# A change to a kernel

A Trainium2 kernel in Tile. Each change is traced through the code before it is run; then its result is given, and at the end why.

## The inputs

From the reference program:

~~~python
D_MODEL = 1024
BATCH = 1
SEQ = 1024
DEPTH = 1
RMS_EPS = 1e-6
SSD_D_INNER = 2 * D_MODEL
SSD_HEADDIM = 64
SSD_N_HEADS = SSD_D_INNER // SSD_HEADDIM
SSD_N_GROUPS = 4
SSD_D_STATE = 128
SSD_CONV = 4
SSD_CHUNK = 128
SSD_CONV_DIM = SSD_D_INNER + 2 * SSD_N_GROUPS * SSD_D_STATE
MLSTM_N_HEADS = 4
MLSTM_D_V = 2 * D_MODEL
MLSTM_D_QK = D_MODEL
MLSTM_HEAD_V = MLSTM_D_V // MLSTM_N_HEADS
MLSTM_HEAD_QK = MLSTM_D_QK // MLSTM_N_HEADS
MLSTM_CONV = 4
MLSTM_CHUNK = 128
D_FF = -(-(8 * D_MODEL) // (3 * 256)) * 256
IN_SPLITS = (SSD_D_INNER,
             SSD_CONV_DIM,
             SSD_N_HEADS,
             2 * MLSTM_D_QK,
             MLSTM_D_V,
             MLSTM_D_V,
             2 * MLSTM_N_HEADS,
             2 * D_MODEL)
D_IN_PROJ = sum(IN_SPLITS)
kernel_name = "hybrid_ssd_mlstm_gated_adaln_block"
_first_inputs = setup_inputs
_narrow_inputs = setup_inputs
~~~

The reference program's inputs, by name, type and shape:

~~~text
x: float32 [1, 1024, 1024]
c: float32 [1, 1024]
w_ada: float32 [1, 1024, 6144]
b_ada: float32 [1, 6144]
w_in: float32 [1, 1024, 13352]
ssd_conv_w: float32 [1, 4, 3072]
ssd_conv_b: float32 [1, 3072]
ssd_dt_bias: float32 [1, 32]
ssd_a_log: float32 [1, 32]
ssd_d: float32 [1, 32]
ssd_norm_w: float32 [1, 2048]
mlstm_conv_w: float32 [1, 4, 2048]
mlstm_conv_b: float32 [1, 2048]
mlstm_if_bias: float32 [1, 8]
mlstm_norm_w: float32 [1, 2048]
w_branch_ssd: float32 [1, 2048, 1024]
w_branch_mlstm: float32 [1, 2048, 1024]
w_out: float32 [1, 1024, 1024]
w_ffn_in: float32 [1, 1024, 5632]
w_ffn_out: float32 [1, 2816, 1024]
final_norm_w: float32 [1024]
~~~

## The kernel

This version passes the check below. Parts that the changes do not touch are left out, as marked.

~~~python
from contextlib import ExitStack
from itertools import chain
import concourse.bass as bass
import concourse.tile as tile
from concourse import mybir
from concourse.masks import make_identity
from concourse._compat import with_exitstack
F32 = mybir.dt.float32
F32R = mybir.dt.float32r
AF = mybir.ActivationFunctionType
ALU = mybir.AluOpType
ADD, SUB, MUL, MAX, MIN = ALU.add, ALU.subtract, ALU.mult, ALU.max, ALU.min
P = 128
S = 1024
D = 1024
KD = 8
NCH = 8
L = 128
FF = 2816
NFF = FF // P
EPS = 1e-6
# ... lines 22 to 28 stand in the diff
OFF_Q, OFF_K, OFF_V, OFF_O, OFF_IF, OFF_G = 5152, 6176, 7200, 9248, 11296, 11304
@with_exitstack
def hybrid_layer(ctx: ExitStack, tc: tile.TileContext, a: dict, out: bass.AP, dbg=None):
    nc = tc.nc
    V, A, G, T, Q = nc.vector, nc.scalar, nc.gpsimd, nc.tensor, nc.sync
    x_in = a["x"][0]
# ... lines 35 to 41 stand in the diff
    def mm_bank():
        return pm.tile([P, 512], F32, name="mm")
    def sc_bank():
        return pc.tile([P, 512], F32, name="sc")
# ... lines 46 to 52 stand in the diff
        return slice(hf * 512, hf * 512 + 512)
    acs_d = tc.dram_tile([32, S], F32, name="acs_d")
    ea_d = tc.dram_tile([32, S], F32, name="ea_d")
    md_d = tc.dram_tile([NCH, 4, 2, L], F32, name="md_d")
    sp_d = tc.dram_tile([2, 4, NCH], F32, name="sp_d")
    y_d = [tc.dram_tile([512, S], F32, name=f"y_d{i}") for i in range(4)]
    u_d = [tc.dram_tile([512, S], F32, name=f"u_d{i}") for i in range(4)]
    tg_d = tc.dram_tile([4096, S], F32, name="tg_d")
    gr_d = tc.dram_tile([2, D], F32, name="gr_d")
    x1_d = tc.dram_tile([S, D], F32, name="x1_d")
# ... lines 63 to 70 left out
    G.affine_select(out=mask01, in_=mask01, pattern=[[1, P]], compare_op=ALU.is_ge, fill=0.0, base=0, channel_multiplier=-1)
    maskn = cp.tile([P, P], F32, name="maskn")
    V.memset(maskn, 0.0)
    G.affine_select(out=maskn, in_=maskn, pattern=[[1, P]], compare_op=ALU.is_ge, fill=-1e30, base=0, channel_multiplier=-1)
    pk0, pk1, pk2 = (cp.tile([P, n], F32, name=f"pk{n}") for n in (56, 120, 112))
    def pack(dst, rows):
        pr = raw_tile()
        r0 = 0
        for src, n in rows:
            Q.dma_start(pr[r0:r0 + n, 0:P], src)
            r0 += n
        ps = sc_bank()
        T.transpose(ps[:, :r0], pr[:r0, 0:P], ident[:r0, :r0])
        V.tensor_copy(dst, ps[:, :r0])
# ... lines 85 to 88 left out
    cact = cp.tile([P, KD], F32, name="cact")
    cth = cp.tile([P, KD], F32, name="cth")
    A.activation(cth, pk0[:, 48:56], AF.Tanh, scale=0.5)
    V.scalar_tensor_tensor(cact, cth, 1.0, pk0[:, 48:56], ADD, MUL)
    V.tensor_scalar(cact, cact, 0.5, None, MUL)
    def split(raw):
        wh = wp.tile([P, 1024], F32R, name="wh", bufs=NWH)
        wl = wp.tile([P, 1024], F32R, name="wl", bufs=NWL)
        A.copy(wh, raw)
        V.tensor_tensor(wl, raw, f(wh), SUB)
        return wh, wl
    def k8(t):
        return t.rearrange("p (k n) -> p k n", n=P)
    def wload(src):
        raw = raw_tile()
# ... lines 104 to 115 stand in the diff
        Q.dma_start(k8(raw), w_ada[:, i * D + k * P:i * D + (k + 1) * P].rearrange("(k p) n -> p k n", p=P))
        if w:
            G.tensor_tensor(k8(raw), k8(raw), cact.unsqueeze(2).broadcast_to([P, KD, P]), MUL)
        else:
            for q in range(KD):
                A.activation(k8(raw)[:, q], k8(raw)[:, q], AF.Copy, scale=cact[:, q:q + 1])
        red = tz_tile("red")[:, 0:P]
        V.tensor_reduce(red, raw.rearrange("p (k n) -> p n k", n=P), mybir.AxisListType.X, ADD)
        ps = sc_bank()
        T.matmul(ps[:, 0:1], lhsT=red, rhs=ones[:, 0:1], start=True, stop=True)
        V.scalar_tensor_tensor(mod[:, w, k:k + 1], ps[:, 0:1], plus, b_ada[:, i * 8 + k:i * 8 + k + 1], ADD, ADD)
    def mod_steps(i, finish, slot):
        for hf in range(2):
            acc = ap.tile([P, 512], F32, name="acc", bufs=1)
            for k2 in range(KD // 2):
                raw = raw_tile().rearrange("p (k n) -> p k n", k=2)
                Q.dma_start(raw, w_ada[k2 * 256:(k2 + 1) * 256, i * D + hf * 512:i * D + hf * 512 + 512].rearrange("(k p) n -> p k n", p=P))
                for k in (0, 1):
                    if k2 + k == 0:
                        V.tensor_scalar(acc, raw[:, 0], cact[:, 0:1], None, MUL)
                    else:
                        V.scalar_tensor_tensor(acc, raw[:, k], cact[:, 2 * k2 + k:2 * k2 + k + 1], acc, MUL, ADD)
# ... lines 138 to 140 left out
    def mod_cols(acc, i, hf, w):
        ps = mm_bank()
        for j in range(4):
            T.matmul(ps[:, j:j + 1], lhsT=acc[:, j * P:(j + 1) * P], rhs=ones[:, 0:1], start=True, stop=True)
        V.scalar_tensor_tensor(mod[:, w, 4 * hf:4 * hf + 4], ps[:, :4], float(w - 2), b_ada[:, i * 8 + 4 * hf:i * 8 + 4 * hf + 4], ADD, ADD)
    def mod_row(acc, i, hf, w):
        row = tz_tile("mrow")[0:1]
        Q.dma_start(row, a["b_ada"][:, i * D + hf * 512:i * D + hf * 512 + 512])
        ps = mm_bank()
        T.matmul(ps[0:1, :], lhsT=ones[:, 0:1], rhs=acc, start=True, stop=True)
        V.tensor_tensor(row, ps[0:1, :], row, ADD)
        Q.dma_start(gr_d[w:w + 1, halves(hf)], row)
    def rms_scale(dst, ss, n):
        V.tensor_scalar(dst, ss, 1.0 / n, EPS, MUL, ADD)
        G.tensor_tensor(dst, dst, mhalf[:, :dst.shape[1]], ALU.pow)
    def to_feat(src, bank, k, w, b, hf):
        for t in range(4):
            T.transpose(bank[:, t * P:(t + 1) * P], src[t][:, k * P:(k + 1) * P], ident)
        A.activation(hf, bank, AF.Identity, scale=mod[:, w, k:k + 1], bias=mod[:, b, k:k + 1])
    def pair_of(hf, hh, hl, e=V):
        V.tensor_copy(hh, hf)
# ... lines 162 to 170 stand in the diff
    NG = 40
    raw = raw_tile()
    for c0, src, n in ((0, OFF_DT, 32), (32, OFF_IF, 8)):
        Q.dma_start(k8(raw)[:, :, c0:c0 + n], w_in[:, src:src + n].rearrange("(k p) n -> p k n", p=P))
    wgh = ap.tile([P, KD, NG], F32R, name="wgh", tag="t2b", bufs=2)
    wgl = ap.tile([P, KD, NG], F32R, name="wgl", tag="t2b", bufs=2)
    V.tensor_copy(wgh, k8(raw)[:, :, 0:NG])
    V.tensor_tensor(wgl, k8(raw)[:, :, 0:NG], f(wgh), SUB)
# ... lines 179 to 181 left out
    ss = cp.tile([P, 8], F32, name="ss")
    rs = cp.tile([P, 8], F32, name="rs")
    xt = []
    for t in range(8):
        xx = xf("xx")
        Q.dma_start(xx, x_in[t * P:(t + 1) * P, :])
        junk = crt("junk")
        A.activation(junk, xx, AF.Square, accum_out=ss[:, t:t + 1])
        rms_scale(rs[:, t:t + 1], ss[:, t:t + 1], D)
# ... lines 191 to 195 left out
    for k in range(KD):
# ... lines 197 to 201 left out
        for hf in range(2):
            fx = sc4("hf")[:, 0:512]
            to_feat(xt[4 * hf:4 * hf + 4], mm_bank(), k, 1, 0, fx)
            pair_of(fx, hh[:, halves(hf)], hl[:, halves(hf)], (V, G)[hf])
        for ps, (wh, wl), m in ((psg, wg, NG), (psb, wB, P)):
            for hf in range(2):
                for n, (ww, xx) in enumerate(((wh, hh), (wh, hl), (wl, hh))):
                    T.matmul(ps[:m, hf], lhsT=ww[:, k, :m], rhs=xx[:, halves(hf)], start=k == 0 and n == 0, stop=k == KD - 1 and n == 2)
# ... lines 210 to 216 left out
    cb_s = pk1[:, 96:120]
    cw_m = pk2[:, 0:64].rearrange("p (k t) -> p k t", k=4)
    cb_m = pk2[:, 64:80]
    nw_s = pk2[:, 80:96]
    nw_m = pk2[:, 96:112]
    dskip = cp.tile([P, 16], F32, name="dskip")
    db = raw_tile()[:, 0:32]
    Q.dma_start(db, a["ssd_d"].broadcast_to([P, 32]))
# ... lines 225 to 231 stand in the diff
            ps = mm_bank()
            n = 0
            for k in range(KD):
                hh, hl = hT[k]
                for ww, xx in ((wh, hh), (wh, hl), (wl, hh)):
                    T.matmul(ps, lhsT=ww[:, k, :], rhs=xx[:, halves(hf)], start=n == 0, stop=n == 23)
                    n += 1
            epi(hf, ps)
        next(later, None)
    def conv_tile(col, cw, cb, ti, pre=None):
        dst = xf("xf")
        cr = crt("cr")
        def epi(hf, ps):
            A.copy(cr[:, halves(hf)], ps)
            A.activation(dst[:, halves(hf)], ps, AF.Identity, scale=cw[:, 3, ti:ti + 1], bias=cb[:, ti:ti + 1])
        if pre is None:
# ... lines 248 to 251 left out
        for sh in (1, 2, 3):
            V.scalar_tensor_tensor(dst[:, sh:], cr[:, :S - sh], cw[:, 3 - sh, ti:ti + 1], dst[:, sh:], MUL, ADD)
        A.activation(cr, dst, AF.Tanh)
        V.scalar_tensor_tensor(dst, cr, 1.0, dst, ADD, MUL)
        return dst
    def gate_tile(j):
        def epi(hf, ps):
            tg = tz_tile("tz")
            A.activation(tg, ps, AF.Tanh, scale=0.5)
# ... lines 261 to 266 stand in the diff
        return ap.tile([P, NCH, NG], F32, name=name, tag=tag, bufs=NXF if tag == "xf" else 2)
    bias = cp.tile([NG, 1], F32, name="bias")
    Q.dma_start(bias[0:32], a["ssd_dt_bias"].rearrange("o h -> h o"))
    Q.dma_start(bias[32:40], a["mlstm_if_bias"].rearrange("o h -> h o"))
    fac = cp.tile([P, NG], F32, name="fac")
    Q.dma_start(fac[:, 0:32], a["ssd_a_log"].broadcast_to([P, 32]))
    A.activation(fac[:, 0:32], fac[:, 0:32], AF.Exp)
    V.memset(fac[:, 32:NG], 1.0)
    V.tensor_scalar(fac, fac, -1.0, None, MUL)
    g0 = sc4("g0")[0:NG]
    A.activation(g0, psg[:NG].rearrange("p two n -> p (two n)"), AF.Identity, bias=bias)
    ps = sc_bank()
    for c in range(NCH):
        T.transpose(ps[:, c * 64:c * 64 + NG], chv(g0)[:, c, :], ident[:NG, :NG])
    gt, e0, z0, q0 = g320("xf", "gt"), g320("t2c", "e0"), g320("t2c", "z0"), g320("xf", "q0")
# ... lines 282 to 285 left out
    A.activation(e0, gt, AF.Abs)
    A.activation(e0, e0, AF.Exp, scale=-1.0)
# ... lines 288 to 301 left out
    T.matmul(pcum, lhsT=mask01, rhs=flat(e0), start=True, stop=True)
    T.matmul(ptot, lhsT=ones, rhs=flat(e0), start=True, stop=True)
# ... lines 304 to 313 left out
    arow, erow = (ap.tile([P, 1024], F32, name=n, tag="t4", bufs=2)[0:32] for n in ("arow", "erow"))
# ... lines 315 to 328 left out
    mloc, mnew, min_, spr, gm, gl = (sm[:, i, :] for i in range(6))
# ... lines 330 to 355 left out
    A.activation(em_t, em_t, AF.Exp, scale=-1.0)
# ... lines 357 to 361 left out
    def ssd_bc(g):
        b = conv_tile(OFF_B + P * g, cw_s, cb_s, 16 + g, pre=psb if g == 0 else None)
        cc = conv_tile(OFF_C + P * g, cw_s, cb_s, 20 + g)
        cbm, bt = xf("cbm"), xf("bt")
        for q in range(2):
            ps = sc_bank()
            for c in range(4):
                sl = slice((4 * q + c) * L, (4 * q + c + 1) * L)
# ... lines 370 to 373 left out
            for c in range(4):
                sl = slice((4 * q + c) * L, (4 * q + c + 1) * L)
# ... lines 376 to 378 left out
    def ssd_pair(g, j, grp):
        cc, cbm, bt = grp
        r = 4 * g + j
        h0 = 2 * r
# ... lines 383 to 411 left out
        st = sc4("st")
# ... lines 413 to 418 left out
        for q in range(2):
# ... lines 420 to 424 left out
            for c in range(c0, 4):
                ch = 4 * q + c
                T.matmul(yy[:, 1, c * L:(c + 1) * L], lhsT=st[:, (ch - 1) * L:ch * L], rhs=cc[:, ch * L:(ch + 1) * L], start=True, stop=True)
            lo, hi = q * 512 + c0 * L, (q + 1) * 512
            V.tensor_tensor(Y[:, lo:hi], yy[:, 1, c0 * L:512], ebs[q][:, c0 * L:512], MUL)
            V.tensor_tensor(Y[:, lo:hi], yy[:, 0, c0 * L:512], Y[:, lo:hi], ADD)
            if q == 0:
                A.copy(Y[:, 0:L], yy[:, 0, 0:L])
        V.scalar_tensor_tensor(Y, xs, dskip[:, r:r + 1], Y, MUL, ADD)
        if r not in ZLATE:
            z_gate(r, Y)
        else:
            Q.dma_start(u_d[g][j * P:(j + 1) * P, :], Y)
    def z_gate(r, Y=None):
        dst = u_d[r // 4][(r % 4) * P:(r % 4 + 1) * P, :]
        if Y is None:
            Y = ld("Yz")
            Q.dma_start(Y, dst)
        def epi(hf, ps):
            sl = halves(hf)
            tz = tz_tile("tz")
            A.activation(tz, ps, AF.Tanh, scale=0.5)
# ... lines 447 to 452 stand in the diff
        else:
            for q in range(2):
                sq = tz_tile("sq")
                A.activation(sq, Y[:, halves(q)], AF.Square)
                G.tensor_tensor(sqacc[:, halves(q)], sqacc[:, halves(q)], sq, ADD)
    def ml_q(h):
        return [conv_tile(OFF_Q + 256 * h + P * j, cw_m, cb_m, 2 * h + j) for j in range(2)]
    def ml_k(h):
        return [conv_tile(OFF_K + 256 * h + P * j, cw_m, cb_m, 8 + 2 * h + j) for j in range(2)]
    def ml_v(h):
        vt = [xf("vt") for _ in range(4)]
        for u in range(2):
            col = OFF_V + 512 * h + 256 * u
            ws = []
            for kh in range(2):
                raw = raw_tile()
                Q.dma_start(raw.rearrange("p (k n) -> p k n", n=256), w_in[kh * 512:kh * 512 + 512, col:col + 256].rearrange("(k p) n -> p k n", p=P))
                ws.append([w.rearrange("p (k n) -> p k n", n=256) for w in split(raw)])
            for i in range(4):
                ps = mm_bank().rearrange("p (c n) -> p c n", c=2)
                for c in range(2):
                    sl = slice((2 * i + c) * L, (2 * i + c + 1) * L)
                    lo, hi = (0, 1, 2, 3), (4, 5, 6, 7)
                    if i + c == 0:
                        order = ((0, 0, lo), (1, 0, lo), (0, 1, lo), (0, 0, hi), (1, 0, hi), (0, 1, hi))
                    else:
                        order = ((0, 1, lo), (0, 1, hi), (0, 0, lo), (1, 0, lo), (0, 0, hi), (1, 0, hi))
                    ops = [(x_, w_, k) for x_, w_, ks in order for k in ks]
                    for n, (x_, w_, k) in enumerate(ops):
                        T.matmul(ps[:, c], lhsT=hT[k][x_][:, sl], rhs=ws[k // 4][w_][:, k % 4], start=n == 0, stop=n == 23)
# ... lines 483 to 488 stand in the diff
        V.memset(f(vhl[:, 0, 512:514]), 1.0)
        V.memset(f(vhl[:, 1, 512:514]), 0.0)
    VC = ((0, 256), (256, 514))
    def ml_scan(h, q, k, v):
        C = ap.tile([P, 2, 514], F32, name="C")
        CH = CL = None
        for c in range(NCH):
            sl = slice(c * L, (c + 1) * L)
            md = ap.tile([P, 2, L], F32, name="md", bufs=2)
            Q.dma_start(md, md_d[c, h, :, :].unsqueeze(0).broadcast_to([P, 2, L]))
            sps = sc_bank()
            for j in range(2):
                T.matmul(sps[:, 0:L], lhsT=k[j][:, sl], rhs=q[j][:, sl], start=j == 0, stop=j == 1)
            Dm = ap.tile([P, L], F32, name="Dm", tag="t05", bufs=2)
            V.scalar_tensor_tensor(Dm, md[:, 0, :], lib_t[:, c, h:h + 1], maskn, ADD, MIN)
# ... lines 504 to 507 left out
            V.tensor_tensor(sc[:, 1], Dm, f(sc[:, 0]), SUB)
            vps = v[c // 2][:, halves(c % 2)]
# ... lines 510 to 530 left out
            if c < NCH - 1:
# ... lines 532 to 534 left out
                kw = ap.tile([P, 2, 256], F32R, name="kw", tag="t2c", bufs=2)
# ... lines 536 to 539 left out
                for j in range(2):
                    cps = n2_bank()
                    js = slice(j * P, (j + 1) * P)
# ... lines 543 to 564 left out
            A.activation(ht.rearrange("p (i n) -> p i n", i=2), num[:, :, 0:256], AF.Copy, scale=sm4[:, 4:5])
            hps = sc_bank()
            for j in range(4):
                T.transpose(hps[:, j * P:(j + 1) * P], ht[:, j * P:(j + 1) * P], ident)
            if c % 2 == 0:
                yb = sc4("yb").rearrange("p (j l) -> p j l", j=4)
            A.copy(yb[:, :, (c % 2) * L:(c % 2 + 1) * L], hps.rearrange("p (j l) -> p j l", l=L))
            if c % 2 == 1:
                G.dma_start(y_d[h].rearrange("(j p) l -> p j l", p=P)[:, :, (c - 1) * L:(c + 1) * L], yb)
    gates = list(range(32))
    def gp(n):
        for _ in range(n):
            if gates:
                gate_tile(gates.pop(0))
    grp = ssd_bc(0)
    gp(2)
    for g in range(4):
        for j in range(4):
            ssd_pair(g, j, grp)
            if j == 1:
# ... lines 585 to 590 stand in the diff
        rb = sqacc
        ps = mm_bank()
        for c in range(8):
            T.matmul(ps[:, c:c + 1], lhsT=sqacc[:, c * P:(c + 1) * P], rhs=ones[:, 0:1], start=True, stop=True)
        V.tensor_scalar(rcol, ps[:, 0:8], 0.25 / 2048.0, EPS, MUL, ADD)
        G.tensor_tensor(rcol, rcol, mhalf, ALU.pow)
        V.tensor_scalar(rcol, rcol, 0.25, None, MUL)
        for c4 in range(2):
            ps = mm_bank()
            for c in range(4):
                dg = ap.tile([P, P], F32, name="dg", tag="t05", bufs=2)
                V.tensor_scalar(dg, ident, rcol[:, c4 * 4 + c:c4 * 4 + c + 1], None, MUL)
                T.matmul(ps[:, c * P:(c + 1) * P], lhsT=ones, rhs=dg, start=True, stop=True)
            A.copy(rb[:, c4 * 512:c4 * 512 + 512], ps)
        return rb
    zl = list(ZLATE)
    for h in range(4):
        ml_scan(h, q, k, v)
        if h < 3:
            q = ml_q(h + 1)
        for _ in range(GZ[h]):
            z_gate(zl.pop(0))
        if not zl:
            gp(GP[h] - NLAST)
            rb = ssd_rms()
        else:
# ... lines 617 to 817 stand in the diff
def kernel(**inputs):
    import numpy as _np
    import concourse.bacc as _bacc
    from concourse.bass_utils import run_bass_kernel_spmd as _run
    nc = _bacc.Bacc("TRN2", target_bir_lowering=False, num_devices=1)
    arrays, aps = {}, {}
    for name in _INS:
        v = _np.ascontiguousarray(inputs[name])
        arrays[f"in_{name}_dram"] = v
        aps[name] = nc.dram_tensor(f"in_{name}_dram", v.shape, mybir.dt.from_np(v.dtype), kind="ExternalInput").ap()
    out = nc.dram_tensor("out_0_dram", (1, S, D), F32, kind="ExternalOutput").ap()
# ... lines 829 to 832 left out
~~~

## The check

Each version is built for the chip and then run in the instruction-level simulator with its race detector on. The run must end, and the outputs must be finite and agree with the reference within bounds. A version can fail by a data race, a semaphore race, a deadlock, NaN or inf, wrong values, a read of memory that it has not written, or a refusal by the build. The simulator fills memory that was never written with NaN and refuses most reads of bytes that still belong to an earlier tile. Tile gives a tile its slot at its first write; tiles of one tag take their slots in the order in which the code first writes them, while other ready work may be reordered; a deadlock over slots is found when the kernel is built.

## Change 1, to the kernel above

~~~diff
--- before.py
+++ after.py
@@ -22,7 +22,6 @@
 NXF, NCR, NSC, NLD, NRAW, NWH, NWL = 10, 2, 2, 2, 2, 3, 2
 GP = (10, 9, 6, 5)
 NLAST = 3
-NB1 = 13
 ZLATE = (1, 2, 3, 5, 6, 11, 13, 14, 15)
 GZ = (3, 0, 1, 5)
 OFF_Z, OFF_X, OFF_B, OFF_C, OFF_DT = 0, 2048, 4096, 4608, 5120
@@ -35,7 +34,9 @@
     w_in = a["w_in"][0]
     w_ada = a["w_ada"][0]
     cp = ctx.enter_context(tc.tile_pool(name="const", bufs=1))
-    wp = ctx.enter_context(tc.tile_pool(name="weights", bufs=2))
+    ctxW = ExitStack()
+    wp = ctxW.enter_context(tc.tile_pool(name="weights", bufs=2))
+    wr = ctxW.enter_context(tc.tile_pool(name="raw", bufs=2, side="right"))
     pm = ctx.enter_context(tc.tile_pool(name="ps_mm", bufs=2, space=bass.MemoryType.PSUM))
     pc = ctx.enter_context(tc.tile_pool(name="ps_sc", bufs=2, space=bass.MemoryType.PSUM))
     pn = ctx.enter_context(tc.tile_pool(name="ps_n2", bufs=2, space=bass.MemoryType.PSUM))
@@ -46,7 +47,7 @@
     def n2_bank():
         return pn.tile([P, 2, 512], F32, name="n2")
     def raw_tile():
-        return wp.tile([P, 1024], F32, name="raw", bufs=NRAW)
+        return wr.tile([P, 1024], F32, name="raw", bufs=NRAW)
     def f(ap):
         return ap.bitcast(F32)
     def halves(hf):
@@ -104,12 +105,39 @@
         Q.dma_start(k8(raw), src.rearrange("(k p) n -> p k n", p=P))
         wh, wl = split(raw)
         return k8(wh), k8(wl)
-    def wrow(src, gate=None):
+    def wrow(src):
         raw = raw_tile()
         Q.dma_start(raw, src)
-        if gate is not None:
-            G.tensor_tensor(raw, raw, gate, MUL)
         return split(raw)
+    FA = {"A11": 0, "A12": 1, "A22": 2, "S2": 3, "S3": 4, "S4": 5, "S1": 6}
+    fac_d = {n: tc.dram_tile([kk, 7, P, 2, 512], F32, name=f"fac_{n}") for n, kk in (("ssd", 8), ("ml", 8), ("out", 4), ("ffn", 11))}
+    def prep_steps(name, w_d, rawf, pairf):
+        fd = fac_d[name]
+        n = fd.shape[0]
+        def put(r, kk, p0, cnt):
+            wh, wl = pairf()
+            m = cnt * 512
+            A.copy(wh[:, 0:m], r[:, 0:m])
+            V.tensor_tensor(wl[:, 0:m], r[:, 0:m], f(wh[:, 0:m]), SUB)
+            for t, w in enumerate((wh, wl)):
+                G.dma_start(fd[kk, p0:p0 + cnt, :, t, :].rearrange("f p n -> p f n"), f(w[:, 0:m]).rearrange("p (f n) -> p f n", n=512))
+        for kk in range(n):
+            r0, r1 = rawf(), rawf()
+            Q.dma_start(r0, w_d[kk * P:(kk + 1) * P, :])
+            Q.dma_start(r1, w_d[(kk + n) * P:(kk + n + 1) * P, :])
+            put(r0, kk, FA["A11"], 1)
+            yield
+            put(r1, kk, FA["A12"], 2)
+            a11, a21, a12, a22 = r0[:, 0:512], r0[:, 512:], r1[:, 0:512], r1[:, 512:]
+            V.tensor_tensor(a22, a21, a22, ADD)
+            V.tensor_tensor(a21, a11, a21, SUB)
+            V.tensor_tensor(a11, a22, a11, SUB)
+            V.tensor_tensor(a12, a12, a11, SUB)
+            yield
+            put(r0, kk, FA["S2"], 2)
+            yield
+            put(r1, kk, FA["S4"], 2)
+            yield
     mod = cp.tile([P, 4, KD], F32, name="mod")
     def mod_slice(i, w, plus, k):
         raw = raw_tile() if w else ap.tile([P, 1024], F32, name="modraw", tag="t4", bufs=2)
@@ -162,9 +190,10 @@
         e.tensor_tensor(hl, hf, f(hh), SUB)
     ctxA, ctxB = ExitStack(), ExitStack()
     hp = ctxA.enter_context(tc.tile_pool(name="hT", bufs=1))
+    tzp = ctxA.enter_context(tc.tile_pool(name="tz", bufs=2, side="right"))
     ap = ctxB.enter_context(tc.tile_pool(name="phA", bufs=1, side="right"))
     def tz_tile(name):
-        return hp.tile([P, 512], F32, name=name, tag="tz", bufs=2)
+        return tzp.tile([P, 512], F32, name=name, tag="tz", bufs=2)
     def tagged(tag, bufs):
         return lambda name: ap.tile([P, 1024], F32, name=name, tag=tag, bufs=bufs)
     xf, crt, sc4, ld = tagged("xf", NXF), tagged("cr", NCR), tagged("sc4", NSC), tagged("ld", NLD)
@@ -225,7 +254,7 @@
     dbv = db.rearrange("p (j two) -> p j two", two=2)
     V.tensor_copy(dskip[0:64], dbv[0:64, :, 0])
     V.tensor_copy(dskip[64:128], dbv[64:128, :, 1])
-    later = iter(())
+    later, preps = iter(()), iter(())
     def gemm(src, epi, w=None):
         wh, wl = w if w is not None else wload(src)
         for hf in range(2):
@@ -261,6 +290,8 @@
             G.dma_start(tg_d[j * P:(j + 1) * P, halves(hf)], tg)
         col = OFF_G + j * P if j < 16 else OFF_O + (j - 16) * P
         gemm(w_in[:, col:col + P], epi)
+        for _ in range(2):
+            next(preps, None)
     def chv(t):
         return t.rearrange("p (c l) -> p c l", l=L)
     def g320(tag, name):
@@ -447,6 +478,8 @@
             V.scalar_tensor_tensor(tz, tz, 1.0, ps, ADD, MUL)
             G.tensor_tensor(Y[:, sl], Y[:, sl], tz, MUL)
         gemm(w_in[:, OFF_Z + r * P:OFF_Z + (r + 1) * P], epi)
+        for _ in range(2):
+            next(preps, None)
         Q.dma_start(dst, Y)
         if r == 0:
             A.activation(sqacc, Y, AF.Square)
@@ -483,6 +516,8 @@
                 A.copy(vt[i].rearrange("p (c n) -> p c n", c=2)[:, :, u * 256:u * 256 + 256], ps)
                 if i % 2:
                     next(later, None)
+                else:
+                    next(preps, None)
         return vt
     vhls = [ap.tile([P, 2, 514], F32R, name=f"vhl{i}") for i in range(2)]
     for vhl in vhls:
@@ -585,6 +620,10 @@
                 nxt = ssd_bc(g + 1) if g < 3 else None
         grp = nxt
     later = chain(mod_steps(2, mod_row, 0), mod_steps(3, mod_cols, 2), mod_steps(4, mod_cols, 3), mod_steps(5, mod_row, 1))
+    def phase_a_pair():
+        return [ap.tile([P, 1024], F32R, name=n, tag="cr", bufs=NCR) for n in ("fh", "fl")]
+    preps = chain(*(prep_steps(n, w, lambda: ld("fr"), phase_a_pair) for n, w in
+                    (("ssd", a["w_branch_ssd"][0]), ("ml", a["w_branch_mlstm"][0]), ("out", a["w_out"][0]))))
     q, k, v = ml_q(0), ml_k(0), ml_v(0)
     def ssd_rms():
         rcol = cp.tile([P, 8], F32, name="rcol")
@@ -617,201 +656,401 @@
             gp(GP[h])
         if h < 3:
             k, v = ml_k(h + 1), ml_v(h + 1)
-    for _ in later:
+    for _ in chain(later, preps):
         pass
     ctxB.close()
-    bp = ctx.enter_context(tc.tile_pool(name="phB", bufs=1, side="right", reuse_waits="tile"))
     gp(32)
     ctxA.close()
-    b2 = ctx.enter_context(tc.tile_pool(name="phC", bufs=1, reuse_waits="tile"))
-    def pair(name, tag, bufs):
-        return bp.tile([P, 2, 512], F32R, name=name, tag=tag, bufs=bufs)
-    def full(name, tag, bufs):
-        return bp.tile([P, 1024], F32, name=name, tag=tag, bufs=bufs)
-    def small(name, tag="m2", bufs=4):
-        return bp.tile([P, 512], F32, name=name, tag=tag, bufs=bufs)
-    def act_pair(name, j):
-        if j < NB1:
-            return pair(name, "b1", NB1)
-        return b2.tile([P, 2, 512], F32R, name=name, tag="b2", bufs=NFF - NB1)
-    def h2_tile(name, dt=F32R):
-        return b2.tile([P, 2, 512], dt, name=name, tag="h2", bufs=KD)
-    gb = [None]
-    def gate_row(i):
-        gb[0] = full("gb", "gb", 1)
-        Q.dma_start(gb[0], gr_d[i:i + 1, :].broadcast_to([P, D]))
-    ssb = bp.tile([P, 2, 4, 8], F32, name="ssb")
-    def kouter(nk, load, mm):
-        for k in range(nk - 2):
-            w = load(k)
-            for i in range(8):
-                mm(i, w, k == 0, False)
-        w2 = [load(nk - 2), load(nk - 1)]
-        for i in range(8):
-            mm(i, w2[0], False, False)
-            mm(i, w2[1], False, True)
-    def residual(yt, ss, src, bk, ahead=None):
-        for nh in range(2):
-            ns = halves(nh)
-            sq = small("xr")
-            if ahead is None:
-                xr = sq
-                Q.dma_start(xr, src[:, ns])
+    def pool(stack, name, side=None):
+        kw = {"side": side} if side else {}
+        return stack.enter_context(tc.tile_pool(name=name, bufs=1, reuse_waits="tile", **kw))
+    half = [None]
+    def n2_half():
+        if half[0] is None:
+            half[0] = n2_bank()
+            return half[0][:, 0, :]
+        b, half[0] = half[0][:, 1, :], None
+        return b
+    def banks4(odd):
+        return [n2_half() for _ in range(4)] if odd else [mm_bank(), mm_bank(), sc_bank(), sc_bank()]
+    def split_pair(t, pl, name, tag, bufs):
+        m = pl.tile([P, 2, 512], F32R, name=name, tag=tag, bufs=bufs)
+        A.copy(m[:, 0], t)
+        V.tensor_tensor(m[:, 1], t, f(m[:, 0]), SUB)
+        return m
+    L_, H_ = halves(0), halves(1)
+    def strassen(name, b0, b1, order, sink, wq, nw, tq, nt, tmp, rows=False, odd=0):
+        fd = fac_d[name]
+        n = fd.shape[0]
+        B0, B1 = {}, {}
+        def t0(k):
+            if k not in B0:
+                B0[k] = b0(k)
+            return B0[k]
+        def t1(k):
+            if k not in B1:
+                B1[k] = b1(k)
+            return B1[k]
+        def tok(p, k):
+            if p == 6:
+                t2 = tmp()
+                V.tensor_tensor(t2, t1(k)[:, H_], t0(k)[:, L_], SUB)
+                m = split_pair(t2, tq, "tf", "tf", nt)
+                V.tensor_tensor(t1(k)[:, L_], t1(k)[:, L_], t2, SUB)
+                return m
+            src = {1: lambda: t0(k)[:, L_], 2: lambda: t1(k)[:, L_], 3: lambda: t1(k)[:, H_], 4: lambda: t1(k)[:, L_],
+                   5: lambda: t0(k)[:, L_], 7: lambda: t0(k)[:, H_]}[p]()
+            m = split_pair(src, tq, "tf", "tf", nt)
+            if p == 2:
+                x = t0(k)
+                V.tensor_tensor(x[:, L_], x[:, H_], x[:, L_], SUB)
+                V.tensor_tensor(x[:, H_], t1(k)[:, H_], x[:, H_], SUB)
+            return m
+        wf = {1: "A11", 2: "A12", 3: "S4", 4: "A22", 5: "S1", 6: "S2", 7: "S3"}
+        for q, p in enumerate(order):
+            bk = banks4((q + odd) % 2)
+            def operands(k):
+                w = wq.tile([P, 2, 512], F32R, name="wf", tag="wf", bufs=nw)
+                Q.dma_start(f(w), fd[k, FA[wf[p]]])
+                return w, tok(p, k)
+            def mm(i, k, wt):
+                w, t = wt
+                sl = slice(i * P, (i + 1) * P)
+                st, mv = (t, w) if rows else (w, t)
+                for m, (x, y) in enumerate(((0, 0), (0, 1), (1, 0)) if not rows else ((0, 0), (1, 0), (0, 1))):
+                    T.matmul(bk[i], lhsT=st[:, x, sl], rhs=mv[:, y], start=k == 0 and m == 0, stop=k == n - 1 and m == 2)
+            for k in range(n - 2):
+                wt = operands(k)
+                for i in range(4):
+                    mm(i, k, wt)
+            w2 = [operands(n - 2), operands(n - 1)]
+            for i in range(4):
+                mm(i, n - 2, w2[0])
+                mm(i, n - 1, w2[1])
+                sink(p, i, bk[i])
+    def sink_of(ut, tmp, final):
+        U, U3 = {}, {}
+        def sink(p, i, bank):
+            if p == 1:
+                U[i] = ut()
+                A.copy(U[i], bank)
+            elif p == 2:
+                c = tmp()
+                V.tensor_tensor(c, bank, U[i], ADD)
+                final(0, 0, i, c)
+            elif p == 6:
+                V.tensor_tensor(U[i], bank, U[i], ADD)
+            elif p == 7:
+                U3[i] = ut()
+                V.tensor_tensor(U3[i], bank, U[i], ADD)
+            elif p == 5:
+                c = tmp()
+                V.tensor_tensor(c, bank, U3[i], ADD)
+                V.tensor_tensor(U[i], bank, U[i], ADD)
+                final(1, 1, i, c)
+            elif p == 4:
+                V.tensor_tensor(U3[i], bank, U3[i], ADD)
+                final(1, 0, i, U3[i])
             else:
-                xr = ahead[:, ns]
-            V.tensor_tensor(yt[:, ns], bk[nh], xr, ADD)
-            A.activation(sq, yt[:, ns], AF.Square, scale=1.0 / 32.0, accum_out=ss[:, nh:nh + 1])
+                V.tensor_tensor(U[i], bank, U[i], ADD)
+                final(0, 1, i, U[i])
+        return sink
+    ORDER = (1, 2, 6, 7, 5, 4, 3)
+    ctxU, ctxD = ExitStack(), ExitStack()
+    um = pool(ctxU, "merge", "right")
+    wq, tq = pool(ctxD, "wring"), pool(ctxD, "tring")
+    pb1, pb0 = pool(ctxD, "b1"), pool(ctxD, "b0")
+    sg = pool(ctxD, "gates", "right")
+    def ut():
+        return um.tile([P, 512], F32, name="u", tag="u", bufs=8)
+    def ctmp():
+        return sg.tile([P, 512], F32, name="c", tag="c", bufs=2)
+    def gate_load(j, hf):
+        tg = sg.tile([P, 512], F32, name="tgl", tag="tgl", bufs=3)
+        Q.dma_start(tg, tg_d[j * P:(j + 1) * P, halves(hf)])
+        return tg
+    def token_tile(pl, src, k, nw, g0=None):
+        t = pl.tile([P, 1024], F32, name="bt", tag="bt", bufs=8)
+        Q.dma_start(t, src[k // 4][(k % 4) * P:(k % 4 + 1) * P, :])
+        if g0 is not None:
+            og = sg.tile([P, 1024], F32, name="og", tag="og", bufs=1)
+            Q.dma_start(og, tg_d[(g0 + k) * P:(g0 + k + 1) * P, :])
+            V.scalar_tensor_tensor(t, og, 1.0, t, ADD, MUL)
+        A.activation(t, t, AF.Copy, scale=nw[:, k:k + 1])
+        return t
+    am = [um.tile([P, 1024], F32, name="am", tag="am", bufs=8) for _ in range(8)]
+    def final_ssd(ci, tj, i, c):
+        j = 4 * ci + i
+        tg = gate_load(j, tj)
+        V.scalar_tensor_tensor(tg, tg, 1.0, rb[:, halves(tj)], ADD, MUL)
+        V.tensor_tensor(am[j][:, halves(tj)], c, tg, MUL)
+    def final_ml(ci, tj, i, c):
+        j = 4 * ci + i
+        m = am[j][:, halves(tj)]
+        V.scalar_tensor_tensor(c, gate_load(8 + j, tj), 1.0, c, ADD, MUL)
+        V.scalar_tensor_tensor(m, c, 0.5, m, MUL, ADD)
+    strassen("ssd", lambda k: token_tile(pb0, u_d, k, nw_s), lambda k: token_tile(pb1, u_d, k + 8, nw_s),
+             ORDER, sink_of(ut, ctmp, final_ssd), wq, 6, tq, 5, ctmp)
+    strassen("ml", lambda k: token_tile(pb0, y_d, k, nw_m, 16), lambda k: token_tile(pb1, y_d, k + 8, nw_m, 16),
+             ORDER, sink_of(ut, ctmp, final_ml), wq, 6, tq, 5, ctmp, odd=1)
+    ctxD.close()
+    ctxH, ctxP, ctxO = ExitStack(), ExitStack(), ExitStack()
+    hlo = pool(ctxH, "h0")
+    bp = pool(ctxP, "rows")
+    wq, tq = pool(ctxO, "wring"), pool(ctxO, "tring")
+    po = pool(ctxO, "osc", "right")
+    def gate_row(pl, i):
+        g = pl.tile([P, D], F32, name="gb", tag="gb", bufs=1)
+        Q.dma_start(g, gr_d[i:i + 1, :].broadcast_to([P, D]))
+        return g
+    def xr_tile(pl, name="xr", bufs=4):
+        return pl.tile([P, 512], F32, name=name, tag="xr", bufs=bufs)
+    def rows_in(pl, src, t, ci, bufs=4):
+        xr = xr_tile(pl, "xr", bufs)
+        Q.dma_start(xr, src[t * P:(t + 1) * P, halves(ci)])
+        return xr
+    def half_square(pl, yt, ss, ci, bufs=4):
+        A.activation(xr_tile(pl, "sq", bufs), yt[:, halves(ci)], AF.Square, scale=1.0 / 32.0, accum_out=ss[:, ci:ci + 1])
+    def row_rms(ss):
         G.tensor_scalar(ss[:, 2:3], ss[:, 0:1], ss[:, 1:2], EPS, ADD, ADD)
         G.tensor_tensor(ss[:, 3:4], ss[:, 2:3], mhalf[:, 0:1], ALU.pow)
-    def banks8():
-        r = [mm_bank(), mm_bank(), sc_bank(), sc_bank()]
-        for _ in range(2):
-            n2 = n2_bank()
-            r += [n2[:, 0, :], n2[:, 1, :]]
-        return r
-    def branch(src_d, nw, w_d, hf, g0=None):
-        sl = halves(hf)
-        bk = banks8()
-        def load(k):
-            uk = small("uk", "uk", 2)
-            Q.dma_start(uk, src_d[k // 4][(k % 4) * P:(k % 4 + 1) * P, sl])
-            if g0 is not None:
-                tg = gate_load(g0 + k, hf, "og", 1)
-                V.scalar_tensor_tensor(uk, tg, 1.0, uk, ADD, MUL)
-            us = pair("us", "m4", 4)
-            A.activation(us[:, 0], uk, AF.Copy, scale=nw[:, k:k + 1])
-            V.scalar_tensor_tensor(us[:, 1], uk, nw[:, k:k + 1], f(us[:, 0]), MUL, SUB)
-            return us, wrow(w_d[k * P:(k + 1) * P, :])
-        def mm(j, w, first, last):
-            us, (wh, wl) = w
-            js = slice(j * P, (j + 1) * P)
-            for n, (l_, r_) in enumerate(((wh, 0), (wh, 1), (wl, 0))):
-                T.matmul(bk[j], lhsT=l_[:, js], rhs=us[:, r_], start=first and n == 0, stop=last and n == 2)
-        kouter(16, load, mm)
-        return bk
-    def gate_load(j, hf, *tag):
-        tg = small("tgl", *tag)
-        Q.dma_start(tg, tg_d[j * P:(j + 1) * P, halves(hf)])
-        return tg
-    def half_merge(hf, bk=None):
-        sl = halves(hf)
-        if bk is None:
-            bk = branch(u_d[0:4], nw_s, a["w_branch_ssd"][0], hf)
-        am = []
-        for j in range(8):
-            tg = gate_load(j, hf)
-            t = f(act_pair("am", j))[:, 0]
-            V.scalar_tensor_tensor(t, tg, 1.0, bk[j], ADD, MUL)
-            G.tensor_tensor(t, t, rb[:, sl], MUL)
-            am.append(t)
-        bk = branch(y_d, nw_m, a["w_branch_mlstm"][0], hf, 16)
-        mg = []
-        for j in range(8):
-            tg = gate_load(8 + j, hf)
-            V.scalar_tensor_tensor(tg, tg, 1.0, bk[j], ADD, MUL)
-            V.scalar_tensor_tensor(tg, tg, 0.5, am[j], MUL, ADD)
-            m = act_pair("mg", NB1 + j)
-            A.copy(m[:, 0], tg)
-            G.tensor_tensor(m[:, 1], tg, f(m[:, 0]), SUB)
-            mg.append(m)
-        return mg
-    def tokgemm(src, w_d, gate=None):
-        bk = banks8()
-        def mm(i, w, first, last):
-            at, (wh, wl) = w
-            tt, nh = i // 2, i % 2
-            for n, (l_, r_) in enumerate(((0, wh), (0, wl), (1, wh))):
-                T.matmul(bk[i], lhsT=at[:, l_, tt * P:(tt + 1) * P], rhs=r_[:, halves(nh)], start=first and n == 0, stop=last and n == 2)
-        kouter(len(src), lambda k: (src[k], wrow(w_d[k * P:(k + 1) * P, :], gate)), mm)
-        return bk
-    def half_out(hf, mg):
-        gate_row(0)
-        bk = tokgemm(mg, a["w_out"][0], gb[0])
-        x1 = []
-        for tt in range(4):
-            t = hf * 4 + tt
-            ts_ = slice(t * P, (t + 1) * P)
-            x1t = full("x1t", "x1t", 4)
-            ss = ssb[:, 0, tt]
-            residual(x1t, ss, x_in[ts_, :], bk[2 * tt:2 * tt + 2])
-            Q.dma_start(x1_d[ts_, :], x1t)
-            V.tensor_scalar(x1t, x1t, ss[:, 3:4], None, MUL)
-            x1.append(x1t)
-        return x1
-    def half_feat(x1):
-        fx = []
-        for k in range(KD):
-            if k % 2 == 0:
-                t = f(pair("hf2", "m4", 4))
-            to_feat(x1, sc_bank(), k, 3, 2, t[:, k % 2])
-            fx.append(t[:, k % 2])
-        return fx
-    def half_pair(fx):
-        h2 = []
-        for k in range(KD):
-            t = h2_tile("h2")
-            pair_of(fx[k], t[:, 0], t[:, 1])
-            h2.append(t)
-        return h2
+    g1 = gate_row(po, 0)
+    ssb = [bp.tile([P, 4, 8], F32, name=f"ssb{i}") for i in range(2)]
+    x1 = [[None] * 4, [None] * 4]
+    U, U3, R = {}, {}, {}
+    def x1_done(tj, i):
+        t, ss, xt_ = 4 * tj + i, ssb[tj][:, i], x1[tj][i]
+        row_rms(ss)
+        Q.dma_start(x1_d[t * P:(t + 1) * P, :], xt_)
+        V.tensor_scalar(xt_, xt_, ss[:, 3:4], None, MUL)
+    def fold(u, i, ci):
+        V.tensor_tensor(u, u, g1[:, halves(ci)], MUL)
+        V.tensor_tensor(u, u, rows_in(po, x_in, 4 + i, ci), ADD)
+    def x1_part(tj, i, ci, c, u):
+        if x1[tj][i] is None:
+            x1[tj][i] = bp.tile([P, 1024], F32, name="x1t", tag="x1t", bufs=4)
+        V.tensor_tensor(c, c, g1[:, halves(ci)], MUL)
+        V.tensor_tensor(x1[tj][i][:, halves(ci)], c, u, ADD)
+        half_square(po, x1[tj][i], ssb[tj][:, i], ci)
+    def out_sink(p, i, bank):
+        if p == 1:
+            U[i] = ut()
+            A.copy(U[i], bank)
+        elif p == 3:
+            R[i] = po.tile([P, 512], F32, name="r", tag="r", bufs=4)
+            A.copy(R[i], bank)
+        elif p == 2:
+            c = xr_tile(po, "c")
+            V.tensor_tensor(c, bank, U[i], ADD)
+            x1_part(0, i, 0, c, rows_in(po, x_in, i, 0))
+        elif p == 6:
+            V.tensor_tensor(U[i], bank, U[i], ADD)
+        elif p == 7:
+            U3[i] = ut()
+            V.tensor_tensor(U3[i], bank, U[i], ADD)
+            V.tensor_tensor(R[i], R[i], U[i], ADD)
+            fold(R[i], i, 0)
+        elif p == 4:
+            c = xr_tile(po, "c")
+            V.tensor_tensor(c, bank, U3[i], ADD)
+            x1_part(0, i, 1, c, rows_in(po, x_in, i, 1))
+            x1_done(0, i)
+            fold(U3[i], i, 1)
+        else:
+            for ci, u in enumerate((R[i], U3[i])):
+                c = xr_tile(po, "c")
+                x = x1[1][i]
+                if x is None:
+                    x = x1[1][i] = bp.tile([P, 1024], F32, name="x1t", tag="x1t", bufs=4)
+                V.tensor_tensor(c, bank, g1[:, halves(ci)], MUL)
+                V.tensor_tensor(x[:, halves(ci)], c, u, ADD)
+                half_square(po, x, ssb[1][:, i], ci)
+            x1_done(1, i)
+    strassen("out", lambda k: am[k], lambda k: am[4 + k], (1, 3, 2, 6, 7, 4, 5), out_sink, wq, 6, tq, 4,
+             lambda: xr_tile(po, "t2"), rows=True, odd=0)
+    ctxO.close()
+    ctxU.close()
+    def fx(name, tag, bufs):
+        return bp.tile([P, 512], F32, name=name, tag=tag, bufs=bufs)
+    def feat(tj, k):
+        t = fx("f", "f", 2)
+        to_feat(x1[tj], sc_bank() if tj else n2_half(), k, 3, 2, t)
+        return t
+    ctxF = ExitStack()
+    hhi = pool(ctxF, "h2", "right")
+    ps_ = pool(ctxF, "sw", "right")
+    e0 = pool(ctxF, "e0", "right")
+    e1 = [None]
+    act_d = tc.dram_tile([FF, S], F32, name="act_d")
     w1 = a["w_ffn_in"][0]
-    def ffn1(h2):
-        act = []
-        for j in range(NFF):
-            res = []
-            for o in (0, FF):
-                wh, wl = wload(w1[:, o + j * P:o + (j + 1) * P])
-                ps = mm_bank()
-                for k in range(KD):
-                    for n, (ww, r_) in enumerate(((wh, 0), (wh, 1), (wl, 0))):
-                        T.matmul(ps, lhsT=ww[:, k, :], rhs=h2[k][:, r_], start=k == 0 and n == 0, stop=k == KD - 1 and n == 2)
-                res.append(ps)
-            th = small("th2")
-            A.activation(th, res[0], AF.Tanh, scale=0.5)
-            V.scalar_tensor_tensor(th, th, 1.0, res[0], ADD, MUL)
-            V.scalar_tensor_tensor(th, th, 0.5, res[1], MUL, MUL)
-            at = act_pair("act", j)
-            A.copy(at[:, 0], th)
-            G.tensor_tensor(at[:, 1], th, f(at[:, 0]), SUB)
-            act.append(at)
-        return act
-    def ffn2(hf, act):
-        gate_row(1)
-        fw = [small("fw"), small("fw")]
-        for nh in range(2):
-            Q.dma_start(fw[nh], a["final_norm_w"][halves(nh)].unsqueeze(0).broadcast_to([P, 512]))
-        ahead = [None] * 4
-        if hf == 1:
-            ahead = [h2_tile("x2", F32).rearrange("p two n -> p (two n)") for _ in range(4)]
-            for tt in range(4):
-                Q.dma_start(ahead[tt], x1_d[(4 + tt) * P:(5 + tt) * P, :])
-        bk = tokgemm(act, a["w_ffn_out"][0], gb[0])
-        for tt in range(4):
-            t = hf * 4 + tt
-            ts_ = slice(t * P, (t + 1) * P)
-            yt = full("yt", "x1t", 4)
-            ss = ssb[:, 1, tt]
-            residual(yt, ss, x1_d[ts_, :], bk[2 * tt:2 * tt + 2], ahead[tt])
-            for nh in range(2):
-                ns = halves(nh)
-                if nh and t < 7:
-                    G.tensor_tensor(yt[:, ns], yt[:, ns], fw[nh], MUL)
-                    A.activation(yt[:, ns], yt[:, ns], AF.Copy, scale=ss[:, 3:4])
-                else:
-                    V.scalar_tensor_tensor(yt[:, ns], yt[:, ns], ss[:, 3:4], fw[nh], MUL, MUL)
-                Q.dma_start(out[0, ts_, ns], yt[:, ns])
-    mg = half_merge(0)
-    x1a = half_out(0, mg)
-    bk = branch(u_d[0:4], nw_s, a["w_branch_ssd"][0], 1)
-    fx = half_feat(x1a)
-    h2 = half_pair(fx)
-    mg = half_merge(1, bk)
-    x1b = half_out(1, mg)
-    fx = half_feat(x1b)
-    act = ffn1(h2)
-    h2 = half_pair(fx)
-    ffn2(0, act)
-    act = ffn1(h2)
-    ffn2(1, act)
+    def wcols(o, j, rawf):
+        raw = rawf()
+        Q.dma_start(k8(raw), w1[:, o + j * P:o + (j + 1) * P].rearrange("(k p) n -> p k n", p=P))
+        return raw
+    def product(bank, w, b, ks=range(4)):
+        wh, wl = (z.rearrange("p (k n) -> p k n", n=P) for z in w)
+        for k in ks:
+            for n, (ww, r_) in enumerate(((wh, 0), (wh, 1), (wl, 0))):
+                T.matmul(bank, lhsT=ww[:, k, :], rhs=b[k][:, r_], start=k == 0 and n == 0, stop=k == 3 and n == 2)
+        return bank
+    turn = [0]
+    def any_bank():
+        turn[0] += 1
+        return (mm_bank, sc_bank, n2_half, n2_half)[turn[0] % 4]()
+    def htile(name, j):
+        if j % 3 < 2:
+            return e0.tile([P, 512], F32, name=name, tag="hd", bufs=4)
+        return e1[0].tile([P, 512], F32, name=name, tag="hd", bufs=2)
+    def etile(name):
+        return e1[0].tile([P, 512], F32, name=name, tag="e", bufs=5)
+    def head(j):
+        gh, gl = split(wcols(0, j, raw_tile))
+        u1, v = htile("u1", j), htile("v", j)
+        A.copy(u1, product(any_bank(), (gh[:, L_], gl[:, L_]), h0[0:4]))
+        V.tensor_tensor(v, product(any_bank(), (gh[:, H_], gl[:, H_]), h0[4:8]), u1, ADD)
+        tg = e0.tile([P, 512], F32, name="tg", tag="htg", bufs=1)
+        A.activation(tg, v, AF.Tanh, scale=0.5)
+        V.scalar_tensor_tensor(v, tg, 1.0, v, ADD, MUL)
+        return u1, v
+    def wsums(j, rawf):
+        rg, ru = wcols(0, j, rawf), wcols(FF, j, rawf)
+        a11, a12, a21, a22 = rg[:, L_], rg[:, H_], ru[:, L_], ru[:, H_]
+        s1 = ps_.tile([P, 512], F32, name="s1", tag="s1", bufs=1)
+        G.tensor_tensor(s1, a21, a22, ADD)
+        G.tensor_tensor(a21, a11, a21, SUB)
+        G.tensor_tensor(a11, s1, a11, SUB)
+        G.tensor_tensor(a12, a12, a11, SUB)
+        return a11, a21, s1, a22, a12
+    def wpair(s):
+        m = split_pair(s, ps_, "sw", "sw", 5)
+        return m[:, 0], m[:, 1]
+    h0 = [split_pair(feat(0, k), hlo, "h0", "h0", KD) for k in range(KD)]
+    w5 = [wpair(z) for z in wsums(0, raw_tile)]
+    heads = [head(0), head(1)]
+    tf = {n: [] for n in ("t2", "t3", "t1", "t4", "b22")}
+    for k in range(4):
+        b12, b22, b11, b21, d = feat(1, k), feat(1, k + 4), fx("b11", "fb", 2), fx("b21", "fb", 2), fx("d", "fd", 1)
+        G.tensor_tensor(b11, f(h0[k][:, 0]), f(h0[k][:, 1]), ADD)
+        G.tensor_tensor(b21, f(h0[k + 4][:, 0]), f(h0[k + 4][:, 1]), ADD)
+        def put(n, t):
+            tf[n].append(split_pair(t, hhi, n, "h2", 20))
+        V.tensor_tensor(b11, b12, b11, SUB)
+        V.tensor_tensor(d, b22, b11, SUB)
+        put("t2", d)
+        V.tensor_tensor(b12, b22, b12, SUB)
+        put("t3", b12)
+        put("t1", b11)
+        V.tensor_tensor(b21, b21, d, SUB)
+        put("t4", b21)
+        put("b22", b22)
+    ctxP.close()
+    e1[0] = pool(ctxH, "e1")
+    def rw_tile():
+        return e1[0].tile([P, 1024], F32, name="rw", tag="rw", bufs=3)
+    preps = prep_steps("ffn", a["w_ffn_out"][0], raw_tile, lambda: [wp.tile([P, 1024], F32R, name=n, bufs=b) for n, b in (("wh", NWH), ("wl", NWL))])
+    for j in range(NFF):
+        u1, v = heads.pop(0)
+        nxt = iter(wsums(j + 1, rw_tile)) if j + 1 < NFF else iter(())
+        five = list(zip(w5, (tf[n] for n in ("t2", "t3", "t1", "t4", "b22"))))
+        w5 = []
+        if j == 0:
+            bk = [n2_half() for _ in range(4)] + [mm_bank()]
+            for k in range(4):
+                for bank, (w, b) in zip(bk, five):
+                    product(bank, w, b, (k,))
+        for p in range(5):
+            ps = bk[p] if j == 0 else product(any_bank(), *five[p])
+            for z in nxt:
+                w5.append(wpair(z))
+                break
+            if p == 0:
+                V.tensor_tensor(u1, ps, u1, ADD)
+            elif p == 1:
+                u3 = etile("u3")
+                V.tensor_tensor(u3, ps, u1, ADD)
+            elif p == 2:
+                up = etile("up")
+                V.tensor_tensor(up, ps, u3, ADD)
+                V.tensor_tensor(u1, ps, u1, ADD)
+            elif p == 3:
+                V.tensor_tensor(u3, ps, u3, ADD)
+                V.scalar_tensor_tensor(v, v, 0.5, u3, MUL, MUL)
+                G.dma_start(act_d[j * P:(j + 1) * P, L_], v)
+            else:
+                V.tensor_tensor(u1, ps, u1, ADD)
+                tg = etile("tg")
+                A.activation(tg, u1, AF.Tanh, scale=0.5)
+                V.scalar_tensor_tensor(u1, tg, 1.0, u1, ADD, MUL)
+                V.scalar_tensor_tensor(u1, u1, 0.5, up, MUL, MUL)
+                G.dma_start(act_d[j * P:(j + 1) * P, H_], u1)
+        if j + 2 < NFF:
+            heads.append(head(j + 2))
+        if j % 2 == 0:
+            for _ in range(4):
+                next(preps, None)
+    ctxF.close()
+    ctxH.close()
+    ctxW.close()
+    wq, tq = pool(ctx, "wring"), pool(ctx, "tring")
+    pb1, pb0 = pool(ctx, "b1"), pool(ctx, "b0")
+    po = pool(ctx, "fin", "right")
+    g2 = gate_row(po, 1)
+    fw = po.tile([P, D], F32, name="fw")
+    Q.dma_start(fw, a["final_norm_w"].unsqueeze(0).broadcast_to([P, D]))
+    ssf = [po.tile([P, 4, 8], F32, name=f"ssf{i}") for i in range(2)]
+    yts = [po.tile([P, 1024], F32, name="yt", tag="yt", bufs=8) for _ in range(8)]
+    V2, V3 = {}, {}
+    def ut2():
+        return po.tile([P, 512], F32, name="u", tag="u", bufs=8)
+    def act_tile(pl, k):
+        t = pl.tile([P, 1024], F32, name="bt", tag="bt", bufs=11)
+        Q.dma_start(t, act_d[k * P:(k + 1) * P, :])
+        return t
+    def y_part(tj, i, ci, c, u):
+        yt = yts[4 * tj + i]
+        V.tensor_tensor(c, c, g2[:, halves(ci)], MUL)
+        V.tensor_tensor(yt[:, halves(ci)], c, u, ADD)
+        half_square(po, yt, ssf[tj][:, i], ci)
+    def y_done(tj, i):
+        yt, ss, t = yts[4 * tj + i], ssf[tj][:, i], 4 * tj + i
+        row_rms(ss)
+        for ci in range(2):
+            ns = halves(ci)
+            V.scalar_tensor_tensor(yt[:, ns], yt[:, ns], ss[:, 3:4], fw[:, ns], MUL, MUL)
+            Q.dma_start(out[0, t * P:(t + 1) * P, ns], yt[:, ns])
+    def ffn_sink(p, i, bank):
+        if p == 1:
+            V2[i] = ut2()
+            A.copy(V2[i], bank)
+        elif p == 2:
+            c = xr_tile(po, "c")
+            V.tensor_tensor(c, bank, V2[i], ADD)
+            y_part(0, i, 0, c, rows_in(po, x1_d, i, 0))
+        elif p == 6:
+            V.tensor_tensor(V2[i], bank, V2[i], ADD)
+        elif p == 7:
+            V3[i] = ut2()
+            V.tensor_tensor(V3[i], bank, V2[i], ADD)
+        elif p == 5:
+            c = xr_tile(po, "c")
+            V.tensor_tensor(c, bank, V3[i], ADD)
+            V.tensor_tensor(V2[i], bank, V2[i], ADD)
+            y_part(1, i, 1, c, rows_in(po, x1_d, 4 + i, 1))
+            V.tensor_tensor(V2[i], V2[i], g2[:, L_], MUL)
+            V.tensor_tensor(V2[i], V2[i], rows_in(po, x1_d, 4 + i, 0), ADD)
+        elif p == 4:
+            V.tensor_tensor(V3[i], bank, V3[i], ADD)
+            y_part(0, i, 1, V3[i], rows_in(po, x1_d, i, 1))
+            y_done(0, i)
+        else:
+            c = xr_tile(po, "c")
+            yt = yts[4 + i]
+            V.tensor_tensor(c, bank, g2[:, L_], MUL)
+            V.tensor_tensor(yt[:, L_], c, V2[i], ADD)
+            half_square(po, yt, ssf[1][:, i], 0)
+            y_done(1, i)
+    strassen("ffn", lambda k: act_tile(pb0, k), lambda k: act_tile(pb1, k + 11), ORDER, ffn_sink, wq, 5, tq, 6,
+             lambda: xr_tile(po, "t2"), rows=True, odd=0)
 _INS = ["x", "c", "w_ada", "b_ada", "w_in", "ssd_conv_w", "ssd_conv_b", "ssd_dt_bias", "ssd_a_log", "ssd_d", "ssd_norm_w",
         "mlstm_conv_w", "mlstm_conv_b", "mlstm_if_bias", "mlstm_norm_w", "w_branch_ssd", "w_branch_mlstm", "w_out",
         "w_ffn_in", "w_ffn_out", "final_norm_w"]
~~~

### Trace

1. Hunks in order.
 - `NB1` goes.
 - `wp` moves into `ctxW`, and a right-side pool `wr` takes `raw`.
 - `wrow` loses its gate. `fac_d` and `prep_steps` are new: DRAM tiles `[kk,7,P,2,512]` holding hi/lo weight factors.
 - `tz` moves to the right-side `tzp`.
 - `preps` is stepped from `gate_tile`, `z_gate` and `ml_v`, using tags `ld` and `cr`.
 - The tail is rewritten: `strassen` for ssd, ml, out and ffn, an inline seven-product form for FFN-in, DRAM `act_d`, and new pools.

2. Are the stored factors right? For kk=0, n=8, `r0` is [A11 | A21] and `r1` is [A12 | A22]. `put(r0, kk, FA["A11"], 1)` fills index 0 and `put(r1, ..., 2)` fills 1 and 2. Then `a22` becomes S1=A21+A22, `a21` becomes S3=A11-A21, `a11` becomes S2=S1-A11, and `a12` becomes S4=A12-S2. `put(r0, kk, FA["S2"], 2)` stores S2 and S3 at 3 and 4; `put(r1, kk, FA["S4"], 2)` stores S4 and S1 at 5 and 6. This agrees with `FA`. Kk=7 reads rows of tiles 7 and 15. For ffn n=11, the last pair is tiles 10 and 21 of 22.

3. Token side. At p=2, after B21 is split, `x[:, L_]` becomes T1=B12-B11 and `x[:, H_]` becomes T3=B22-B12. At p=6, t2=B22-T1, and `t1(k)[:, L_]` becomes B21-T2, which is -T4. P4 is thus negated, and the sink adds it. B22 stays intact for p=3. In the order `(1, 3, 2, 6, 7, 4, 5)` p=3 reads only B22, so running it early is harmless.

4. Sinks. p2 gives C11, p7 gives U3, p5 gives C22 and turns U into U4, p4 gives C21, and p3 gives C12. In `out_sink`, R=P3+U2, and p5 adds the bank to R (C12) and to U3 (C22), both prescaled by `g1` with x added. `fold` uses rows `4 + i`, the second token half. In `ffn_sink` p5, V2 is scaled by `g2[:, L_]` and gets x1 of `4 + i`, column half 0; p3 adds bank times g2. All four quadrants come out. Scaling the output by the gate equals the old scaling of weight columns.

5. FFN-in. `wsums` returns S2, S3, S1, A22, S4, paired with t2, t3, t1, t4, b22. `head` forms P1 and C11. At j=0 the steps give U2, U3, C22 (`up`), U4, then C21 in `u3` and C12 in `u1`. The tok0 activation is 0.5*(tanh+1)*C11*C21 and tok1's is 0.5*(tanh+1)*C12*C22. At j=21 `nxt` is empty, and no wsums(22) is read. `head(j + 2)` stops at 21. `preps` steps four times at j=0,2,...,20, which is 11 trips for 11 kk, so `fac_ffn` is complete.

6. PSUM. `banks4` alternates mm,mm,sc,sc with four n2 halves: ssd ends on mm/sc and ml starts on n2 (`odd=1`), ends on n2; out starts on mm. Each group has its own bank, so no `start` clears another group's bits, which the Trainium skill's PSUM page warns of per bank and quadrant. At j=0 in the FFN the five interleaved groups lie in four n2 halves and one mm bank, all distinct. N2 calls: 8 from `feat(0)`, 4 from `bk`, and 74 of 149 turns; parity is even, and `half[0]` ends None.

7. Legality. Each V operation has at most one PSUM input (`bank`, `ps`). The new G operations in `wsums` and in b11/b21 touch SBUF only. `Q.dma_start(f(w), fd[...])` is F32 to F32, so no cast on HWDGE. An F32R tile filled through its F32 view already occurs in `V.memset(f(vhl[:, 0, 512:514]), 1.0)`, so the builder does accept that memset; that it accepts this DMA too is likely.

8. Space, per partition, beside the const pool.
 - Old tail: wp 28 KiB, phB 52+4+16+8+4+16+2+0.25, phC 36+32, total 198.25 KiB = 203008 bytes.
 - Branch phase: 28+48+24+20+64+14=198 KiB.
 - Out: 28+32+26.25+40+48+20=194.25.
 - FFN-in: 28+32+26.25+80+22+10=198.25 KiB, again 203008 bytes. `e1` needs 4+10+12=26 KiB in the 26.25 KiB that `bp` leaves.
 - Last phase: 20+24+88+64.25=196.25.
 The const pool gains nothing in the printed lines, so the tail's peak equals one that already fits. Phase A only moves pools between sides.

9. Stack order of pools. Left: cp, wp, hp; then wq,tq,pb1,pb0; then hlo,bp,wq,tq. Right: wr,tzp,ap; then um,sg; then um,po; then hhi,ps_,e0. `ctxB`, `ctxA`, `ctxD`, `ctxO`, `ctxU`, `ctxP`, `ctxF`, `ctxH` and `ctxW` each pop tops only. `ctxP.close()` leaves hlo below, and e1 goes on it.

10. Slots of `ld` (2). R0 and r1 live across four steps. Counted steps: ml_v(0) 4; h=0 z_gates 6, gates 20, ml_v 4 (34); h=1 18+4 (56); h=2 2+12+4 (74); h=3 reaches 80 in three z_gates, which is 20 kk times 4. When `Yz` comes with r0,r1 live, its load waits for r0's last read in step 3, in the same z_gate's steps. That read needs `fh`/`fl` on `cr`, whose holders are released by step 2's G stores, and nothing of Yz. In strict code order the Yz load would sit ahead of the raw load on Q and close a cycle; but a tile without a slot is not ready, and other ready work may pass it. With `Yz` live and r1 waiting, Y's store needs no r1. Whether hidden lines hold `ld` or `cr` longer is not shown.

11. Slots of `x1t` (4) for eight tiles. At p=5, x1[1][i] needs x1[0] released, and its last reads are the `feat(0, k)` transposes, traced later. Do these need anything p=5 holds? They use `n2_half` (p=4's banks, already sunk), `f` in bp and `h0` in hlo, both opened before; p=5 holds mm, sc and xr. x1[0] is finished by `x1_done(0, i)` at p=4. No cycle; reordering again is required, and the work is ready.

12. Other rings. `u` 8 holds U and U3. `hd`: j=0,1 take e0's four, j=2 takes e1, j=3 takes e0's after j=0 ends. `e` 5 covers u3, up, tg. `sw` 5: each new pair follows the product that frees one. `am`: 8 tiles, each half written by final_ssd before final_ml reads it. `raw` 2: wsums(0) consumes both before heads; each ffn prep ends its four steps at once.

13. First writers: `fac_*` by `put`, those of ssd, ml and out drained by `chain(later, preps)` before the branches, `fac_ffn` in the FFN-in loop; `act_d` both halves per j; `x1_d` by `x1_done`; `ssb`/`ssf` columns 0 and 1 before `row_rms`. Closures see the rebinding of `preps`, `po`, `e0`.

14. Weighing: nothing found fails. The riskiest new access is the x1[1] write into x1[0]'s slots, closed by `sc_bank() if tj else n2_half()` with `f` and `h0` in pools opened earlier. The remaining risk is a slot deadlock at build, in `ld` or `x1t`, through unseen lines. The forecast is a pass.

Verdict before the run: it passes the check (chance of passing: 82 in 100).

### Result

The version passed the check. It also gave the right result on a Trainium2 chip.

## Why change 1 passed

A near version deadlocked:

~~~text
DeadlockException: Deadlock detected!
Tile raw_17231 (needed by I-17232, InstDMACopy from kernel.py::888) is waiting for a slot of tag 'raw' (without tag= or offset=, a tile's tag is its name) of pool 'raw' (bufs=2); all of that tag's slots are held by raw_17109, raw_17110.
Tile sw_17376 (needed by I-17377, InstTensorCopy from kernel.py::678) is waiting for a slot of tag 'sw' (without tag= or offset=, a tile's tag is its name) of pool 'sw' (bufs=5); all of that tag's slots are held by sw_17185, sw_17204, sw_17304, sw_17338, sw_17357.
[cut]
~~~

From that version to this one:

~~~diff
--- before.py
+++ after.py
@@ -986,8 +986,7 @@
         if j + 2 < NFF:
             heads.append(head(j + 2))
-        for _ in range(2):
-            next(preps, None)
-    for _ in preps:
-        pass
+        if j % 2 == 0:
+            for _ in range(4):
+                next(preps, None)
     ctxF.close()
     ctxH.close()
~~~

The FFN tail breaks most easily where `prep_steps("ffn", ...)` takes its `r0, r1` from `raw_tile`. `raw` has two slots, and `head(j + 2)` loads through the same tag. `r1` is still read by the fourth piece, `put(r1, kk, FA["S4"], 2)`.

The line that keeps it right is `if j % 2 == 0:` with `for _ in range(4):`. The generator yields four times per kk, so each turn takes and fully reads one pair before the next head asks for `raw`. Even j from 0 to 20 give 11 turns, matching kk = 11.

The near version took two pieces per j. After an even j both slots were held across the next head. Its message says this: `raw_17231` waits, and `raw_17109` and `raw_17110` hold both slots. They are likely the head's tile and `r0`, `r1`. The remaining puts need `wh` and `wl`, whose tiles come after the head's in code order under the rule for one tag. The head's `wh` needs its `raw`, so the cycle closes. The `sw_17376` wait is likely a result of the same stall, since the message is cut.

The order rule comes from the statement of the check, and the slot holders from the message.

The trace in hindsight. The forecast was right. Step 12 decided it with "each ffn prep ends its four steps at once", though it did not spell out the cycle that this avoids: the head's `raw` against the puts' `wh` and `wl`. Step 5 supplies the matching count, 11 trips for 11 kk.

Recounts agree: 80 branch pieces, 149 `any_bank` turns with 74 on `n2_half`, and 203008 bytes in both the old tail and FFN-in.

Steps 10 and 11 rested on reordering, and step 10 also on left-out lines. The pass settles that neither `ld` nor `x1t` closes a slot cycle. Step 8's unseen const pool also fits, since the build succeeded.

To carry over. When a generator holding all slots of a tag is stepped between other users of that tag, check that each turn ends with its tiles fully read, or that its remaining pieces need no tile of a tag that the waiting user takes first.
